# A change to a kernel

A Trainium2 kernel in raw Bass. Each change is traced through the code before it is run; then its result is given, and at the end why.

## The inputs

From the reference program:

~~~python
D_MODEL = 1024
BATCH = 1
SEQ = 1024
DEPTH = 2
D_MIX = D_MODEL
DN_HEADS = 4
DN_DK = 128
DN_DV = 128
DN_CONV = 4
DN_CHUNK = 64
DN_WIDTH = DN_HEADS * DN_DV
DN_KEY_WIDTH = DN_HEADS * DN_DK
GLA_HEADS = 4
GLA_DK = 64
GLA_DV = 128
GLA_GATE_RANK = 16
GLA_TAU = 16.0
GLA_CHUNK = 16
GLA_WIDTH = GLA_HEADS * GLA_DV
GLA_KEY_WIDTH = GLA_HEADS * GLA_DK
IN_SIZES = (DN_KEY_WIDTH, DN_KEY_WIDTH, DN_WIDTH,
            DN_WIDTH,
            DN_HEADS, DN_HEADS,
            GLA_KEY_WIDTH, GLA_KEY_WIDTH, GLA_WIDTH,
            GLA_WIDTH,
            GLA_GATE_RANK)
D_IN_PROJ = 3 * 512 + 512 + 4 + 4 + 256 + 256 + 512 + 512 + 16
DEEPNORM_ALPHA = (2.0 * DEPTH) ** 0.25
DEEPNORM_BETA = (8.0 * DEPTH) ** -0.25
NORM_EPS = 1e-6
GRID_W = 64
N_HEADS = 16
HEAD_DIM = D_MODEL // N_HEADS
NA_ROWS = 8
NA_COLS = 16
NA_QCOLS = NA_COLS
NA_KCOLS = 2 * NA_COLS
GQA_KV_HEADS = 4
GQA_GROUP = N_HEADS // GQA_KV_HEADS
Q_BLOCK = 128
ROPE_THETA = 10000.0
N_GROUPS = 4
TOP_K = 2
def setup_inputs(seed=0):
    out = dict(first_inputs(seed))
    for name, value in second_inputs(seed + 1).items():
        if name != "x":
            out[name + "_2"] = value
    return out
def setup_inputs(seed=0):
    import zlib
    import numpy as np
    out = dict(_drawn_inputs(seed))
    spreads = {}
    factors = {'gla_gate_b': 3.873,
     'dn_norm_g': 7.421,
     'gla_norm_g': 6.919,
     'ada_b_2': 4.082,
     'na_rpb_2': 8.0,
     'gqa_q_norm_2': 33.707,
     'gqa_k_norm_2': 28.215,
     'moe_b_group_2': 8.0,
     'moe_b_expert_2': 6.409}
    for name, (base, spread) in spreads.items():
        noise = np.random.default_rng([zlib.crc32(name.encode()), seed]).standard_normal(out[name].shape)
        drawn = base * np.exp(spread * noise) if base else spread * noise
        out[name] = __import__('jax').numpy.asarray(drawn.astype(out[name].dtype))
    for name, factor in factors.items():
        out[name] = (out[name] * factor).astype(out[name].dtype)
    return out
~~~

## The kernel

This version passes the check below. Parts that the changes do not touch are left out, as marked.

~~~python
import itertools
import numpy as np
import concourse.bass as bass
from concourse import mybir
F32 = mybir.dt.float32
I32 = mybir.dt.int32
ALU = mybir.AluOpType
ACT = mybir.ActivationFunctionType
AX = mybir.AxisListType
P = 128
SEQ = 1024
D = 1024
NT = SEQ // P
NK = D // P
HALF = 512
DEPTH = 2
ALPHA = (2.0 * DEPTH) ** 0.25
NEG = -1e30
NA_ROWS, NA_COLS, NA_KEY_ROWS, NA_KEY_COLS = 8, 16, 12, 32
NA_KEYS = NA_KEY_ROWS * NA_KEY_COLS
DN_HEADS, GLA_HEADS, DN_DK, GLA_DK, GLA_DV, RANK = 4, 4, 128, 64, 128, 16
# ... lines 22 to 60 left out
    for n, first in enumerate((np.maximum(column - 8, 0), column, np.minimum(column + 8, 16))):
        t[:, K_COLS + n * NA_KEY_COLS:K_COLS + (n + 1) * NA_KEY_COLS] = np.where((key >= first) & (key < first + 16), 0, NEG)
    key = i[:, :NA_KEY_ROWS]
    for n, first in enumerate((np.maximum(row - 4, 0), np.minimum(row, 4))):
# ... lines 65 to 75 left out
class Steps:
    def __init__(self, engine, semaphore):
        self.engine, self.semaphore, self.count = engine, semaphore, 0
    def settle(self, instruction):
        self.count += 1
        instruction.then_inc(self.semaphore, 1)
        self.engine.wait_ge(self.semaphore, self.count)
# ... lines 83 to 93 left out
    m.ps = nc.alloc_psum_tensor("ps", [P, 8, HALF], F32)
    m.const = sb("const", [P, K_WIDTH])
    m.x_tok = sb("x_tok", [P, NT, D])
    m.xT = sb("xT", [P, NK, SEQ])
    m.mixT = sb("mixT", [P, NK, SEQ])
    m.work = sb("work", [P, 20 * SEQ])
# ... lines 100 to 102 left out
def ones(m, rows=P):
    return m.const[0:rows, K_ONES:K_ONES + P]
def banks(m, b, rows=P):
# ... lines 106 to 114 left out
def more_memory(nc, m):
    def sb(name, shape, dt=F32):
        return nc.alloc_sbuf_tensor("sb_" + name, shape, dt)
    m.rows = sb("rows", [P, SEQ])
# ... lines 119 to 121 left out
    m.x_dram = nc.dram_tensor("scratch_x", [SEQ, D], F32, kind="Internal").ap()
    m.one, m.eps6, m.eps5 = sb("one", [P, 1]), sb("eps6", [P, 1]), sb("eps5", [P, 1])
# ... lines 124 to 128 left out
    m.mods = nc.dram_tensor("scratch_mods", [DEPTH, 6 * D], F32, kind="Internal").ap()
# ... lines 130 to 132 left out
    m.index = sb("index", [P, QUARTERS], I32)
# ... lines 134 to 136 left out
    m.spare = sb("spare", [P, 3 * HALF + 2 * HD + 512])
# ... lines 138 to 150 left out
MOD_PAIRS = (0, 1, 2, 3, 4, 6)
BEGUN_OUT, BEGUN_TILES = 6, 4
# ... lines 153 to 158 left out
        for name, bank in DELTA_PIECES if kind == DELTA else GATED_PIECES:
# ... lines 160 to 162 left out
def advance(work, n):
    for _ in range(n):
        next(work, None)
# ... lines 166 to 169 left out
def halves(ap):
    return [ap[:, half * HALF:(half + 1) * HALF] for half in range(2)]
SUB = P // 2
def diagonal(ap, block):
    rows = slice(block * SUB, (block + 1) * SUB)
# ... lines 175 to 187 left out
    b.X, b.XT, b.BT, b.T1 = unit[15], unit[16], unit[17:19], unit[19]
    b.wT, b.u, b.vn = b.BT[0], b.T1, b.X
    b.raw, b.kT, b.qT, b.vT = unit[20:23], unit[23], unit[24], unit[25]
# ... lines 191 to 196 left out
    b.beta_rows, b.rows, b.r_rows = (unit[n][:, at:at + QUARTER] for n, at in ((6, QUARTER), (19, 0), (19, QUARTER)))
# ... lines 198 to 222 left out
def hybrid_stage(nc, m, l, a):
# ... lines 224 to 241 left out
    x_back, z_silued, c_ready, upper_ready = (s[f"signal_{n}"] for n in range(71, 75))
# ... lines 243 to 257 left out
        bank, n = place[job, name]
# ... lines 259 to 261 left out
        bank, n = place[job, name]
# ... lines 263 to 267 left out
    with nc.Block() as block:
        @block.sync
        def _(sp):
# ... lines 271 to 280 left out
            if l == 0:
                sp.dma_start(m.const[:, 0:K_LEVEL], a["constants"][:, 0:K_LEVEL]).then_inc(first_constants, 16)
                for half in range(2):
                    tiles = slice(half * NT // 2, (half + 1) * NT // 2)
# ... lines 285 to 327 left out
            for job, kind in enumerate(JOBS[1:], 1):
                before = job - 1
                pairs = iter(range(len(MOD_PAIRS) * (job - 2), len(MOD_PAIRS) * (job - 1)) if job >= 2 else ())
# ... lines 331 to 366 left out
        def _(pe):
# ... lines 368 to 506 left out
            def norm_sums(job):
                first = norms_before[job]
# ... lines 509 to 675 left out
            first = prologue(0)
# ... lines 677 to 697 left out
        def _(act):
# ... lines 699 to 791 left out
            def norm_roots(job):
                first = norms_before[job]
# ... lines 794 to 901 left out
            first = prologue(0)
# ... lines 903 to 911 left out
        def _(pool):
            st = Steps(pool, s["pool_step"])
# ... lines 914 to 966 left out
        def _(dve):
            st = Steps(dve, s["dve_step"])
# ... lines 969 to 1043 left out
            def mix(job):
                first, g = norms_before[job], job - DN_HEADS
# ... lines 1046 to 1057 left out
            def modulate(j, slot):
# ... lines 1059 to 1109 left out
            def gated_body(j, work):
# ... lines 1111 to 1113 left out
                def exponent(n):
                    size = 2 * LEVELS[n]
                    blocks = B.rearrange("p (b n) -> p b n", n=size)
# ... lines 1117 to 1145 left out
                for i in range(n_levels + 1):
# ... lines 1147 to 1154 left out
                    if i == 4:
                        dve.tensor_tensor(chunks(b.k_dec), chunks(B)[:, :, P - 1:P].to_broadcast([P, NT, P]), chunks(B),
                                          ALU.subtract).then_inc(kd_diff, 1)
# ... lines 1158 to 1176 left out
            for n, (t, g) in enumerate(groups):
                if n % 2 == 0:
                    dve.wait_ge(turned_x, n + 1)
                    dve.tensor_copy(m.xT[:, 4 * g:4 * g + 4, t * P:(t + 1) * P], chunks(m.ps[:, n % 6, :])).then_inc(
# ... lines 1181 to 1203 left out
            first = prologue(0)
# ... lines 1205 to 1219 left out
    for dst, src in rows:
        sp.dma_start(dst, src.partition_broadcast(P)).then_inc(semaphore, 16)
def load_out_weights(sp, m, w_out, semaphore):
    for k in range(0, NK, 2):
        sp.dma_start(m.xT[:, k:k + 2, :], w_out[k * P:(k + 2) * P, :].rearrange("(k p) n -> p k n", p=P)).then_inc(
            semaphore, 16)
def out_stage(nc, m, ln_g, ln_b, eps, gate=None, modulate=None, x_store=None, background=None, begun=0):
# ... lines 1227 to 1236 left out
    with nc.Block() as block:
        @block.sync
        def _(sp):
            if gate is not None:
                load_rows(sp, [(gate_row, gate)], gate_loaded)
            load_rows(sp, [(g_row, ln_g), (b_row, ln_b)], rows_loaded)
            if modulate is not None:
                load_rows(sp, [(scale_row, modulate[1]), (shift_row, modulate[0])], shift_loaded)
            if background is not None:
                background(sp)
        @block.tensor
        def _(pe):
            def turn(n):
                pe.wait_ge(h_done if modulate is not None else x_done, n + 1)
                if n:
                    pe.wait_ge(copied, 2 * n)
                src = h[n % 3] if modulate is not None else m.x_tok[:, order[n], :]
                for half in range(2):
                    for k in range(4):
                        last = pe.transpose(m.ps[:, 6 + half, k * P:(k + 1) * P],
                                            src[:, (4 * half + k) * P:(4 * half + k + 1) * P], ident(m))
                    last.then_inc(turned, 1)
            for n, t in enumerate(order):
                if n >= 3:
                    pe.wait_ge(y_taken, n - 2)
                first = 0 if t == 0 else begun if t in part_of else 0
                for half in range(2):
                    for k in range(begun if t < BEGUN_TILES else 0, NK):
                        last = pe.matmul(m.ps[:, 2 * (n % 3) + half, :], m.mixT[:, k, t * P:(t + 1) * P],
                                         m.xT[:, k, half * HALF:(half + 1) * HALF],
                                         start=(k == first), stop=(k == NK - 1))
                last.then_inc(y_ready, 1)
                if n >= 2:
                    turn(n - 2)
            turn(NT - 2)
            turn(NT - 1)
        @block.scalar
        def _(act):
            def copy_out(n):
                t = order[n]
                for half in range(2):
                    act.wait_ge(turned, 2 * n + half + 1)
                    act.copy(m.mixT[:, 4 * half:4 * half + 4, t * P:(t + 1) * P],
                             chunks(m.ps[:, 6 + half, :])).then_inc(copied, 1)
            act.preload_act_table_set("natural_log_exp_and_others")
            for n, t in enumerate(order):
                root = m.cols[:, t:t + 1]
                act.wait_ge(var_ready, n + 1)
                act.activation(root, m.moments[:, t, 1:2], ACT.Ln, bias=eps[:]).then_inc(ln_ready, 1)
                act.wait_ge(ln_ready, n + 1)
                act.activation(root, root, ACT.Exp, scale=-0.5).then_inc(root_ready, 1)
                if n >= 2:
                    copy_out(n - 2)
                if x_store is not None:
                    act.wait_ge(x_done, n + 1)
                    act.dma_start(x_store[t * P:(t + 1) * P, :], m.x_tok[:, t, :]).then_inc(x_stored, 16)
            copy_out(NT - 2)
            copy_out(NT - 1)
            if x_store is not None:
                act.wait_ge(x_stored, 16 * NT)
        @block.vector
        def _(dve):
# ... lines 1299 to 1303 left out
            for n, t in enumerate(order):
# ... lines 1305 to 1327 left out
                dve.scalar_tensor_tensor(x, x, m.moments[:, t, 0:1], g_row, ALU.subtract, ALU.mult).then_inc(centred, 1)
# ... lines 1329 to 1341 left out
    m.xT, m.mixT = m.mixT, m.xT
HD = 64
GRID = 64
def relative_bias(sp, m, a):
    s = m.sem
    rows = m.work[0:120, 14 * SEQ:14 * SEQ + 2 * P].rearrange("p (j n) -> p j n", j=2)
# ... lines 1348 to 1351 left out
    zeros = m.work[0:NA_COLS, 14 * SEQ + HALF:14 * SEQ + HALF + 12 * NA_KEY_COLS]
    for first in (0, 244, 248, 252):
        sp.dma_start(m.bias_dram[:, first:first + 4, :, :].rearrange("c r t k -> c (r t k)"), zeros).then_inc(s["stored"], 16)
    with sp.Fori(0, NA_COLS) as i:
        for kind in range(3):
            dst = m.bias_dram[bass.ds((NA_COLS - 1) - i, 1), 4:244, kind, :]
            sp.dma_start(dst.rearrange("a (j p) k -> p (a j) k", p=120),
# ... lines 1359 to 1365 stand in the diff
BIAS_LOADS = 16 * NA_ROWS
MOVES = 16 * 16
OUT_BEGUN = ((0, 0, 6), (0, 1, 7), (1, 0, 2))
def neighbourhood_stage(nc, m, a):
    s = m.sem
    loaded = s["loaded_a"], s["loaded_b"], s["loaded_c"]
    bias_loaded, moved, masked = (s["loaded_d"], s["loaded_e"]), s["prefetched"], s["signal_0"]
# ... lines 1373 to 1379 stand in the diff
    at = [8 * SEQ]
    def take(n):
        at[0] += n
        assert at[0] <= 20 * SEQ
        return m.work[:, at[0] - n:at[0]]
    v_tiles = [take(16 * P).rearrange("p (g b n) -> p g b n", b=HALF_TILES, n=P) for _ in range(2)]
    bias = [take(6 * NA_KEYS).rearrange("p (h r n) -> p h r n", h=2, n=3 * NA_KEY_COLS) for _ in range(2)]
    prob = [[take(NA_KEYS) for _ in range(2)] for _ in range(2)]
    probT = take(2 * NA_KEYS).rearrange("p (h n) -> p h n", h=2)
# ... lines 1389 to 1394 stand in the diff
            def load_weights(j, pair):
                load_columns(sp, w[j], a["na_w_qkv_2"][0], pair * P + (2 - j) * D, P, loaded[j])
            def load_bias(u):
                pair, half = divmod(u, 2)
                for row in range(NA_ROWS):
                    first = 4 + pair * 30 + 7 - 4 * half - row
                    src = m.bias_dram[:, first:first + 30, :, :].rearrange("c (h r) t k -> c h (r t k)", h=2)
                    sp.dma_start(bias[u % 2][row * NA_COLS:(row + 1) * NA_COLS, :, :, :].rearrange("p h r n -> p h (r n)"),
                                 src[:, :, 0:3 * NA_KEYS]).then_inc(bias_loaded[u % 2], 16)
            def move_values(pair):
                tiles = v.rearrange("p (g e n) -> p e g n", e=2, n=P)
                for row in range(4):
                    for b, first in enumerate(NA_FIRST_KEY):
                        src = row % 2 * GRID + first
                        sp.dma_start(v_tiles[pair % 2][row * NA_KEY_COLS:(row + 1) * NA_KEY_COLS, :, b, :],
                                     tiles[src:src + NA_KEY_COLS, row // 2, :, :]).then_inc(moved, 16)
            for j in range(3):
                load_weights(j, 0)
            for pair in range(pairs):
                if pair:
                    sp.wait_ge(biased, 2 * NT * (pair - 1) + NT)
                load_bias(2 * pair)
                sp.wait_ge(projected, PIECES * pair + 2)
                if pair + 1 < pairs:
# ... lines 1419 to 1452 stand in the diff
                        for n in range(4 * NK):
                            t, k = 4 * j + n // NK, n % NK
                            last = pe.matmul(m.ps[:, bank, n // NK * P:(n // NK + 1) * P],
                                             m.xT[:, k, t * P:(t + 1) * P], w[0][:, k, :],
                                             start=(k == 0), stop=(k == NK - 1))
                            if n == 4 * NK - 1:
                                last.then_inc(projected, 1)
                            if n % 4 == 3:
                                yield
            def scores(i):
                pair, t = divmod(i, NT)
# ... lines 1464 to 1471 stand in the diff
                    last = pe.matmul(m.ps[:, head, 0:NA_KEYS].rearrange("p (r c) -> p r c", c=NA_KEY_COLS),
                                     q[pair % 2][d, t * P:(t + 1) * P],
                                     keys[:, 4 * half:4 * half + NA_KEY_ROWS,
                                          NA_FIRST_KEY[b]:NA_FIRST_KEY[b] + NA_KEY_COLS], start=True, stop=True)
                last.then_inc(scored, 1)
            def turn(i):
# ... lines 1478 to 1481 left out
                for head, done in enumerate((turned_a, turned_b)):
# ... lines 1483 to 1485 left out
                    last.then_inc(done, 1)
            def weigh(i):
                pair, t = divmod(i, NT)
                half, tile = divmod(t, HALF_TILES)
                blocks = NA_KEYS // P
# ... lines 1491 to 1502 left out
            def begin_out():
                pe.wait_ge(out_loaded, 16 * (NK // 2))
                for t, half, bank in OUT_BEGUN:
                    for k in range(pairs - 1):
                        pe.matmul(m.ps[:, bank, :], m.mixT[:, k, t * P:(t + 1) * P], m.xT[:, k, half * HALF:(half + 1) * HALF],
# ... lines 1508 to 1512 left out
            for i in range(count):
                pair, t = divmod(i, NT)
                if t == 0:
                    work = project(pair + 1) if pair + 1 < pairs else begin_out()
# ... lines 1517 to 1543 stand in the diff
                    p = prob[i % 2][head]
                    act.activation(p, p, ACT.Exp, bias=top[:, column(i, head)], scale=-1.0,
                                   accum_out=total[:, column(i, head)]).then_inc(exponent, 1)
            for piece in range(PIECES):
                evict(piece)
# ... lines 1549 to 1555 stand in the diff
                    for piece in range(done[0], done[1]):
                        evict(PIECES + piece)
                act.wait_ge(turned_a, i + 1)
                if i:
                    act.wait_ge(weighed, i)
                act.copy(probT[:, 0, :], m.ps[:, 3, 0:NA_KEYS]).then_inc(copied_a, 1)
# ... lines 1562 to 1570 stand in the diff
                tile = bias[u % 2][:, head, :, :]
                masks.settle(dve.scalar_tensor_tensor(tile, tile, -1.0, each_chunk(columns_of, NA_KEY_ROWS),
                                                      ALU.mult, ALU.subtract))
                masks.settle(dve.tensor_tensor(tile, tile, spread(rows, 3 * NA_KEY_COLS), ALU.subtract))
            def add_bias(i):
                pair, t = divmod(i, NT)
                half, b = divmod(t, HALF_TILES)
# ... lines 1578 to 1580 left out
                for head in range(2):
                    by_rows = [ap.rearrange("p (r c) -> p r c", c=NA_KEY_COLS) for ap in
                               (prob[i % 2][head], m.ps[:, head, 0:NA_KEYS])]
                    kind = slice(NA_KIND[b] * NA_KEY_COLS, (NA_KIND[b] + 1) * NA_KEY_COLS)
# ... lines 1585 to 1598 left out
            def finish(i):
                pair, t = divmod(i, NT)
                half, b = divmod(t, HALF_TILES)
                tokens = m.mixT[:, pair, half * HALF:(half + 1) * HALF].rearrange("p (r c) -> p r c", c=GRID)
                dve.wait_ge(weighed, i + 1)
                dve.tensor_copy(tokens[:, :, b * NA_COLS:(b + 1) * NA_COLS],
# ... lines 1605 to 1624 stand in the diff
ROPE_HALF = 16
def rope_table():
    t = np.arange(SEQ, dtype=np.int32)
    pos = np.stack([t // GRID, t % GRID], axis=-1).astype(np.float32)
# ... lines 1629 to 1635 left out
GQA_WIDE, GQA_BEGUN = (GROUP + 2) * HD, NT // 2
def first_bank(piece):
    return 4 + piece % NT if piece < GQA_BEGUN or NT <= piece < NT + 3 else piece - GQA_BEGUN if piece < NT else 7
# ... lines 1639 to 1667 left out
def load_group_weights(sp, weights, w, g, semaphores):
    for (dst, col, n), semaphore in zip(((slice(0, 4 * HD), g * 4 * HD, 4 * HD),
                                         (slice(4 * HD, 5 * HD), g * HD + D, HD),
                                         (slice(5 * HD, 6 * HD), g * HD + (D + KV_HEADS * HD), HD)), semaphores):
        load_columns(sp, w[:, :, dst], weights, col, n, semaphore)
def grouped_query_stage(nc, m, a):
    s = m.sem
    loaded, tables = s["loaded_a"], s["loaded_b"]
# ... lines 1676 to 1694 left out
    with nc.Block() as block:
        @block.sync
        def _(sp):
            sp.dma_start(gain_q, a["gqa_q_norm_2"][0].partition_broadcast(P)).then_inc(tables, 16)
            sp.dma_start(gain_k, a["gqa_k_norm_2"][0].partition_broadcast(P)).then_inc(tables, 16)
            sp.dma_start(rope, a["rope"].rearrange("(t p) n -> p t n", p=P)).then_inc(tables, 16)
            for g in range(1, KV_HEADS):
                sp.wait_ge(projected, GQA_PIECES * (g - 1) + NT - GQA_BEGUN)
                load_group_weights(sp, a["gqa_w_qkv_2"][0], w, g, (loaded,) * 3)
            sp.wait_ge(projected, GQA_PIECES * (KV_HEADS - 1) + NT - GQA_BEGUN)
            load_out_weights(sp, m, a["gqa_w_o_2"][0], s["stored"])
            sp.wait_ge(s["stored"], 16 * (NK // 2))
        @block.tensor
        def _(pe):
            def project(g):
                for n in range(GQA_PIECES):
                    piece = piece_number(g, n)
# ... lines 1712 to 1714 left out
                    if bank == 7:
                        pe.wait_ge(evicted, piece)
                    elif piece >= NT:
                        pe.wait_ge(evicted, piece - NT + 1)
                    if n == 0:
                        pe.wait_ge(loaded, 48 * g)
                    if n < NT:
                        for k in range(NK):
                            last = pe.matmul(m.ps[:, bank, 0:WIDE], m.xT[:, k, n * P:(n + 1) * P], w[:, k, :],
                                             start=(k == 0), stop=(k == NK - 1))
                            if k == NK - 1:
                                last.then_inc(projected, 1)
                            if k % 2 == 1:
                                yield
                    else:
# ... lines 1730 to 1737 left out
                        last.then_inc(projected, 1)
                        yield
            def scores(i):
# ... lines 1741 to 1743 left out
                if i == 0:
                    pe.wait_ge(evicted, GQA_EARLY)
                elif i == NT // 2:
                    pe.wait_ge(evicted, GQA_LATE_PIECE + 2)
                elif i % 16 == 0:
                    pe.wait_ge(evicted, GQA_PIECES * (g + 1))
# ... lines 1750 to 1777 left out
            first = project(0)
# ... lines 1779 to 1798 left out
        def _(act):
            def evict(g, n):
                piece = piece_number(g, n)
                if piece >= GQA_BEGUN:
                    act.wait_ge(projected, piece + 1 - GQA_BEGUN)
                if n < NT:
                    act.copy(raw[:, n, :], m.ps[:, first_bank(piece), 0:WIDE]).then_inc(evicted, 1)
                    if n % half_tiles == half_tiles - 1:
                        half = n // half_tiles
                        tiles = slice(half * half_tiles, (half + 1) * half_tiles)
                        act.wait_ge(evicted, GQA_PIECES * g + n + 1)
# ... lines 1810 to 1816 left out
                        else:
                            act.activation(square, raw[:, tiles, 0:n_norm * HD], ACT.Square).then_inc(squared, 1)
                else:
                    half, j = divmod(n - NT, 3) if g else FIRST_TURNS[n - NT]
                    dst = q[g % 2][j] if j < 2 else k2[g % 2]
                    act.copy(dst[:, half * HALF:(half + 1) * HALF], m.ps[:, first_bank(piece), :]).then_inc(evicted, 1)
            def take_root(g, half):
                act.wait_ge(summed, 2 * g + half + 1)
                roots = root_heads[:, :, QUERIES] if (g, half) == (0, 1) else root_heads
                act.activation(roots, roots, ACT.Ln, bias=m.eps6[:], scale=1.0 / HD).then_inc(s["signal_19"], 1)
# ... lines 1827 to 1856 left out
            for i in range(count):
                g, n = divmod(i, 16)
                more = g + 1 < KV_HEADS
                units = sum(sum(units_of(g, before)) for before in range(n))
                done = [pieces_done(units + x) for x in (0, units_of(g, n)[0], sum(units_of(g, n)))]
# ... lines 1862 to 1878 left out
        def rotate(engine, st, g, half, of=slice(0, n_norm)):
            tiles = slice(half * half_tiles, (half + 1) * half_tiles)
# ... lines 1881 to 1910 left out
        def _(pool):
            st = Steps(pool, s["pool_step"])
            pool.wait_ge(scaled, 1)
            rotate(pool, st, 0, 1, QUERIES)
            for g in range(1, KV_HEADS):
                for half in range(2):
                    rotate(pool, st, g, half)
        @block.vector
        def _(dve):
# ... lines 1920 to 1946 left out
            st = Steps(dve, s["dve_step"])
# ... lines 1948 to 1980 left out
N_GROUPS, PER_GROUP, N_EXPERTS, D_EXPERT, TOP_K = 4, 8, 32, 512, 2
# ... lines 1982 to 1989 left out
N_BLOCKS = N_FIXED + OVERFLOW
# ... lines 1991 to 2001 left out
def blocks_in_turn():
# ... lines 2003 to 2005 left out
    while wide or middle or narrow:
        ahead = strips - 3 * len(order)
        of = narrow if ahead > 0 and len(narrow) > 1 else wide or middle or narrow if ahead < 0 else middle or wide or narrow
# ... lines 2009 to 2013 left out
    for w, block in enumerate(order):
# ... lines 2015 to 2021 left out
def out_route_stage(nc, m, l, a, ln_g, ln_b, gate, modulate, x_affine=None, begun=()):
# ... lines 2023 to 2029 left out
    early, late, last = (["early", 0], ["late", 0], ["last", 0])
# ... lines 2031 to 2040 left out
    top_g, g_id, first, prob, den = (take(late, NT, 1) for _ in range(5))
    prod, chosen, key = take(late, NT * N_EXPERTS), take(late, NT, PER_GROUP), take(late, NT, PER_GROUP)
    top_e, e_loc, e2 = take(late, NT, 2), take(late, NT, 2), take(late, NT, 1)
    pairs = TOP_K * NT
# ... lines 2045 to 2049 left out
    larger, before = take(late, N_EXPERTS, N_EXPERTS), take(early, N_EXPERTS)
    blocks = take(last, pairs, N_BLOCKS)
# ... lines 2052 to 2066 left out
    with nc.Block() as block:
# ... lines 2068 to 2157 left out
        def _(act):
            def copy_out(t):
                for half in range(2):
                    act.wait_ge(turned, 2 * t + half + 1)
                    act.copy(m.mixT[:, 4 * half:4 * half + 4, t * P:(t + 1) * P],
                             chunks(m.ps[:, 6 + half, :])).then_inc(copied, 1)
            act.preload_act_table_set("natural_log_exp_and_others")
            for t in range(NT):
                root = m.cols[:, t:t + 1]
                act.wait_ge(var_ready, t + 1)
                act.activation(root, m.moments[:, t, 1:2], ACT.Ln, bias=m.eps5[:]).then_inc(ln_ready, 1)
                act.wait_ge(ln_ready, t + 1)
                act.activation(root, root, ACT.Exp, scale=-0.5).then_inc(root_ready, 1)
                if t:
                    copy_out(t - 1)
            copy_out(NT - 1)
            for n, part in enumerate((diff, e2)):
                act.wait_ge(exp_in, n + 1)
                act.activation(part, part, ACT.Exp).then_inc(exp_out, 1)
        @block.gpsimd
        def _(pool):
            pool.iota(tokens_i, pattern=[[P, NT]], base=0, channel_multiplier=1).then_inc(tokens_made, 1)
            pool.wait_ge(slots_ready, 1)
            pool.wait_ge(h_stored, 16 * NT)
            for g in range(strips_of(0)):
                gather_strip(pool, m, experts.x[0][:, g, :], m.slots[:, g, 0:1]).then_inc(gathered, 16)
            pool.wait_ge(gathered, 16 * strips_of(0))
        @block.vector
        def _(dve):
            st = Steps(dve, s["dve_step"])
# ... lines 2188 to 2348 left out
    m.xT, m.mixT = m.mixT, m.xT
# ... lines 2350 to 2364 left out
    here, other, work = (t.rearrange("p a n -> p (a n)") for t in (turned_place[:], other_place[:], m.work[:].unsqueeze(1)))
# ... lines 2366 to 2390 left out
    def strip_sums(bank, rows=slice(0, P)):
# ... lines 2392 to 2430 left out
    def _(act):
        for n in range(n_blocks):
            act.wait_ge(up_ready, n + 1)
            if n >= 2:
                act.wait_ge(h_turned, n - 1)
            act.activation(b.act[n % 2][:, 0:strips[n], :], strip_sums(2 + 2 * (n % 2))[:, 0:strips[n], 0:P], ACT.Silu).then_inc(silued, 1)
# ... lines 2437 to 2475 left out
def experts_stage(nc, m, a, l, gate, ln_rows=(), columns=()):
# ... lines 2477 to 2485 left out
    with nc.Block() as block:
# ... lines 2487 to 2531 left out
        def _(pool):
            def scatter(n):
                pool.wait_ge(y_copied, n + 1)
                at = TURNS[n]
                for g in range(strips_of(at)):
                    scatter_strip(pool, m, b.y[n % 2][:, g, :], m.targets[:, g, at:at + 1]).then_inc(scattered[n % 2], 16)
            ahead = 5
            for n in range(1, N_FIXED):
                if n >= 2:
                    pool.wait_ge(x_turned, n - 1)
                at = TURNS[n]
                for g in range(strips_of(at)):
                    gather_strip(pool, m, b.x[n % 2][:, g, :], m.slots[:, g, at:at + 1]).then_inc(gathered[n % 2], 16)
                if n >= ahead:
                    scatter(n - ahead)
            for n in range(N_FIXED - ahead, N_FIXED):
                scatter(n)
            for n in range(N_FIXED - 2, N_FIXED):
                pool.wait_ge(scattered[n % 2], strips_before(n))
        def loaded(n, part, half):
# ... lines 2552 to 2559 left out
        expert_engines(nc, m, block, b, [strips_of(at) for at in TURNS], WEIGHTS, loaded,
                       lambda n: (gathered[n % 2], strips_before(n)), lambda n: (scattered[n % 2], strips_before(n)))
    end_stage(nc, m)
    overflow_blocks = nc.values_load(m.overflow[0:1, OVERFLOW:OVERFLOW + 1], min_val=0, max_val=OVERFLOW)
    with nc.If(overflow_blocks > 0):
        with nc.Fori(0, OVERFLOW) as o:
            with nc.If(overflow_blocks > o):
                with nc.Block() as block:
                    @block.sync
                    def _(sp):
                        expert = sp.value_load(m.overflow[0:1, bass.ds(o, 1)], min_val=0, max_val=N_EXPERTS - 1)
                        load_expert(sp, m, a, l, b, 0, expert, (gate_up_loaded[0], down_loaded[0]))
                    @block.gpsimd
                    def _(pool):
                        pool.tensor_copy(m.index[:].unsqueeze(2), m.slots[:, :, bass.ds(o + N_FIXED, 1)]).then_inc(s["pool_step"], 1)
                        pool.wait_ge(s["pool_step"], 1)
                        for g in range(QUARTERS):
                            gather_strip(pool, m, b.x[0][:, g, :], m.index[:, g:g + 1]).then_inc(m.pool_dma[l]["gathered_more"], 16)
                        pool.wait_ge(m.pool_dma[l]["gathered_more"], (o + 1) * 16 * QUARTERS)
                        pool.sem_inc(tokens_ready, 1)
                        pool.tensor_copy(m.index[:].unsqueeze(2), m.targets[:, :, bass.ds(o + N_FIXED, 1)]).then_inc(s["pool_step"], 1)
                        pool.wait_ge(s["pool_step"], 2)
                        pool.wait_ge(y_copied, 1)
                        for g in range(QUARTERS):
                            scatter_strip(pool, m, b.y[0][:, g, :], m.index[:, g:g + 1]).then_inc(
                                m.pool_dma[l]["scattered_more"], 16)
                        pool.wait_ge(m.pool_dma[l]["scattered_more"], (o + 1) * 16 * QUARTERS)
# ... lines 2587 to 2592 left out
def combine_stage(nc, m, l, out=None, first_weights=None):
# ... lines 2594 to 2598 left out
    ln_g, ln_b, shift, scale = [m.cols2[:, 8 * n:8 * n + 8] for n in range(4)]
# ... lines 2600 to 2605 left out
    with nc.Block() as block:
        @block.sync
        def _(sp):
            for t in range(NT):
                sp.dma_start(y_both[t], m.y_dram[t * TOP_K * P:(t + 1) * TOP_K * P, :].rearrange(
                    "(p c) d -> p (c d)", c=TOP_K)).then_inc(y_loaded[t], 16)
            if out is None:
                load_group_weights(sp, first_weights, group_buffers(m).w, 0, first_loaded)
                for loaded in first_loaded:
                    sp.wait_ge(loaded, 16)
            if out is not None:
                for t in range(NT):
                    sp.wait_ge(x_done, t + 1)
                    sp.dma_start(out[t * P:(t + 1) * P, :], m.x_tok[:, t, :]).then_inc(out_stored, 16)
                sp.wait_ge(out_stored, 16 * NT)
        @block.tensor
        def _(pe):
            if out is not None:
                return
            w = group_buffers(m).w
            def turn(t):
                pe.wait_ge(normed, t + 1)
                if t >= 2 and t % 2 == 0:
                    pe.wait_ge(copied_a, ACT_TURNED * (t // 2))
                    pe.wait_ge(copied_b, (NK - ACT_TURNED) * (t // 2))
                for k in range(NK):
                    last = pe.transpose(m.ps[:, k // 2, k % 2 * 2 * P + t % 2 * P:k % 2 * 2 * P + (t % 2 + 1) * P],
                                        m.x_tok[:, t, k * P:(k + 1) * P], ident(m))
                last.then_inc(turned, 1)
            def begin_projection(n):
                for loaded in first_loaded:
                    pe.wait_ge(loaded, 16)
                pe.wait_ge(copied_a, ACT_TURNED * (n // 2 + 1))
                pe.wait_ge(copied_b, (NK - ACT_TURNED) * (n // 2 + 1))
                for k in range(NK):
                    pe.matmul(m.ps[:, 4 + n, 0:GQA_WIDE], m.xT[:, k, n * P:(n + 1) * P], w[:, k, :],
                              start=(k == 0), stop=(k == NK - 1))
            for t in range(3):
                turn(t)
            for n in range(GQA_BEGUN):
                begin_projection(n)
                turn(3 + n)
            turn(NT - 1)
# ... lines 2649 to 2652 left out
        def _(act):
# ... lines 2654 to 2660 left out
            def moments(t):
                act.wait_ge(x_mixed, t + 1)
                act.activation(scrap, m.x_tok[:, t, :], ACT.Copy, accum_out=x_sum[:, t:t + 1]).then_inc(x_summed, 1)
# ... lines 2664 to 2688 left out
        def _(dve):
            st = Steps(dve, s["dve_step"])
# ... lines 2691 to 2721 left out
            if out is None:
# ... lines 2723 to 2725 left out
                dve.tensor_tensor(shift, shift, ln_b, ALU.add).then_inc(columns_ready, 1)
# ... lines 2727 to 2746 left out
def program(nc, a, out):
    m = make_memory(nc)
    more_memory(nc, m)
    mods = [[m.mods[l, n * D:(n + 1) * D] for n in range(6)] for l in range(DEPTH)]
    for l in range(DEPTH):
        hybrid_stage(nc, m, l, a)
        if l + 1 < DEPTH:
# ... lines 2754 to 2760 stand in the diff
        else:
            grouped_query_stage(nc, m, a)
        x_affine = (a["ln_g_2"][l - 1, 1], a["ln_b_2"][l - 1, 1]) if l else None
        out_route_stage(nc, m, l, a, a["ln_g_2"][l, 0], a["ln_b_2"][l, 0], mods[l][2], mods[l][3:5], x_affine,
                        begun=OUT_BEGUN if l % 2 == 0 else ())
        ln_rows = a["ln_g_2"][l, 1], a["ln_b_2"][l, 1]
        if l + 1 < DEPTH:
            experts_stage(nc, m, a, l, mods[l][5], columns=(*ln_rows, *mods[l + 1][0:2]))
            combine_stage(nc, m, l, first_weights=a["gqa_w_qkv_2"][0])
        else:
            experts_stage(nc, m, a, l, mods[l][5], ln_rows)
            combine_stage(nc, m, l, out=out[0])
INPUTS = ["x", "w_in", "conv_w", "dn_a_log", "dn_dt_bias", "gla_gate_w2", "gla_gate_b", "dn_norm_g", "gla_norm_g",
          "w_out", "ln_g", "ln_b", "c_2", "ada_w_2", "ada_b_2", "ln_g_2", "ln_b_2", "na_w_qkv_2", "na_rpb_2",
# ... lines 2775 to 2789 left out
~~~

## The check

Each version is built for the chip and then run in the instruction-level simulator with its race detector on. The run must end, and the outputs must be finite and agree with the reference within bounds. A version can fail by a data race, a semaphore race, a deadlock, NaN or inf, wrong values, a read of memory that it has not written, or a refusal by the build. The simulator fills memory that was never written with NaN and refuses most reads of bytes that still belong to an earlier tile.

## Change 1, to the kernel above

~~~diff
--- before.py
+++ after.py
@@ -1359,7 +1359,14 @@
                          rows[:, :, bass.ds(i + (48 - 8 * kind), NA_KEY_COLS)]).then_inc(s["stored"], 16)
     sp.wait_ge(s["stored"], 16 * (3 * NA_COLS + 4))
 NA_STEPS = NT * (D // P)
-PIECES = 6
+PIECES = 9
+UNITS = [(3, 2), (3, 3)] * (NT // 2)
+P1, P6, P2, P7, P5, P4, P3 = range(2, PIECES)
+ACT_READS, DVE_READS = (0, 1, P1, P2), (P6, P7, P5, P4, P3)
+def pieces_after(units):
+    return units // 8 if units < 16 else 2 + (units - 16) // 4
+def block_of(xT, token_half, k_half):
+    return xT[:, k_half * NK // 2:(k_half + 1) * NK // 2, token_half * HALF:(token_half + 1) * HALF]
 HALF_TILES = GRID // NA_COLS
 NA_FIRST_KEY = (0, 8, 24, 32)
 NA_KIND = (0, 1, 1, 2)
@@ -1373,7 +1380,12 @@
     out_loaded = s["stored"]
     (projected, evicted, scored, biased, exponent, inverted, normalised, turned_a, turned_b, copied_a, copied_b,
      weighed, finished) = (s[f"signal_{n}"] for n in range(1, 14))
+    added, x_sums_ready, w_sums_ready, x_back = (s[f"signal_{n}"] for n in range(14, 18))
     pairs, count = D // P, NA_STEPS
+    blocks = [m.spare[:, n * HALF:(n + 1) * HALF].rearrange("p (k n) -> p k n", n=P) for n in range(3)]
+    base = m.spare[:, 3 * HALF:4 * HALF]
+    A11, A12, A21, A22 = (block_of(m.xT, n // 2, n % 2) for n in range(4))
+    S1, S2, S3, S4 = (m.x_tok[:, 2 * n:2 * n + 2, :].rearrange("p a (b n) -> p (a b) n", n=HALF) for n in range(4))
     w = [m.work[:, j * SEQ:(j + 1) * SEQ].rearrange("p (k n) -> p k n", k=NK) for j in range(3)]
     q, kT = ([m.work[:, (3 + 2 * j + n) * SEQ:(4 + 2 * j + n) * SEQ] for n in range(2)] for j in range(2))
     v = m.work[:, 7 * SEQ:8 * SEQ]
@@ -1389,6 +1401,11 @@
     top, total, inverse = m.cols[:, 0:32], m.cols[:, 32:64], m.cols2[:, 0:32]
     def column(i, head):
         return slice(2 * (i % 16) + head, 2 * (i % 16) + head + 1)
+    def done_by(pair, t):
+        units = sum(sum(of) for of in UNITS[:t])
+        return [PIECES * pair + pieces_after(n) for n in (units, units + UNITS[t][0], units + sum(UNITS[t]))]
+    B11, B21, B12, B22 = (w[1 + n // 2][:, n % 2 * NK // 2:(n % 2 + 1) * NK // 2, :] for n in range(4))
+    T1, (T2, T3, T4) = B12, blocks
     with nc.Block() as block:
         @block.sync
         def _(sp):
@@ -1419,34 +1436,50 @@
                     load_weights(0, pair + 1)
                 if pair >= 2:
                     sp.wait_ge(weighed, NT * (pair - 1))
-                sp.wait_ge(evicted, PIECES * pair + 2)
+                sp.wait_ge(evicted, len(ACT_READS) * pair + 2)
                 move_values(pair)
-                sp.wait_ge(projected, PIECES * pair + 4)
-                if pair + 1 < pairs:
-                    load_weights(1, pair + 1)
                 if pair:
                     sp.wait_ge(biased, 2 * NT * pair)
                 load_bias(2 * pair + 1)
-                sp.wait_ge(projected, PIECES * pair + 6)
+                sp.wait_ge(projected, PIECES * (pair + 1))
                 if pair + 1 < pairs:
-                    load_weights(2, pair + 1)
+                    for j in range(1, 3):
+                        load_weights(j, pair + 1)
             load_out_weights(sp, m, a["na_w_o_2"][0], out_loaded)
+            for t in range(NT):
+                sp.dma_start(m.x_tok[:, t, :], m.x_dram[t * P:(t + 1) * P, :]).then_inc(x_back, 16)
             sp.wait_ge(out_loaded, 16 * (NK // 2))
+            sp.wait_ge(x_back, 16 * NT)
         @block.tensor
         def _(pe):
+            factors = {P1: (B11, A11), P2: (B21, A12), P3: (B22, S4), P4: (T4, A22), P5: (T1, S1), P6: (T2, S2), P7: (T3, S3)}
+            def wait_bank(piece):
+                if piece >= 2:
+                    pair, j = divmod(piece - 2, PIECES)
+                    if j in ACT_READS:
+                        pe.wait_ge(evicted, len(ACT_READS) * pair + ACT_READS.index(j) + 1)
+                    else:
+                        pe.wait_ge(added, len(DVE_READS) * pair + DVE_READS.index(j) + 1)
             def project(pair):
                 for j in range(PIECES):
-                    piece, bank = PIECES * pair + j, 6 + j % 2
-                    if piece >= 2:
-                        pe.wait_ge(evicted, piece - 1)
-                    if j % 2 == 0:
-                        pe.wait_ge(loaded[j // 2], 16 * (pair + 1))
+                    piece = PIECES * pair + j
+                    bank = 6 + piece % 2
+                    wait_bank(piece)
+                    if j == 0:
+                        pe.wait_ge(loaded[0], 16 * (pair + 1))
+                    elif j == P1:
+                        pe.wait_ge(loaded[1], 16 * (pair + 1))
+                    elif j == P6:
+                        pe.wait_ge(w_sums_ready, pair + 1)
+                        if pair == 0:
+                            pe.wait_ge(x_sums_ready, 4)
                     if j >= 2:
-                        for k in range(NK):
-                            last = pe.matmul(m.ps[:, bank, :], w[j // 2][:, k, :],
-                                             m.xT[:, k, j % 2 * HALF:(j % 2 + 1) * HALF],
-                                             start=(k == 0), stop=(k == NK - 1))
-                            if k == NK - 1:
+                        of_w, of_x = factors[j]
+                        for k in range(NK // 2):
+                            last = pe.matmul(m.ps[:, bank, :], of_w[:, k, :], of_x[:, k, :],
+                                             start=(k == 0 and j not in (P2, P4, P3)),
+                                             stop=(k == NK // 2 - 1), skip_group_check=j in (P2, P4, P3))
+                            if k == NK // 2 - 1:
                                 last.then_inc(projected, 1)
                             yield
                     else:
@@ -1464,8 +1497,9 @@
                 half, b = divmod(t, HALF_TILES)
                 if i:
                     pe.wait_ge(biased, 2 * i)
-                if b == 0:
-                    pe.wait_ge(evicted, PIECES * pair + 5 + half)
+                if t == 0:
+                    pe.wait_ge(evicted, len(ACT_READS) * (pair + 1))
+                    pe.wait_ge(added, len(DVE_READS) * (pair + 1))
                 for head in range(2):
                     d = slice(64 * head, 64 * head + 64)
                     keys = kT[pair % 2][d, :].rearrange("p (r c) -> p r c", c=GRID)
@@ -1517,27 +1551,29 @@
                 if i + 1 < count:
                     scores(i + 1)
                 if pair + 1 < pairs or t >= 3:
-                    advance(work, 3 if pair + 1 < pairs else 2)
+                    advance(work, UNITS[t][0] if pair + 1 < pairs else 2)
                 turn(i)
                 if pair + 1 < pairs or t >= 3:
-                    advance(work, 3 if t < NT - 1 else 4)
+                    advance(work, UNITS[t][1] if pair + 1 < pairs else 3 if t < NT - 1 else 4)
                 weigh(i)
         @block.scalar
         def _(act):
             def evict(piece):
                 pair, j = divmod(piece, PIECES)
-                half = slice(j % 2 * HALF, (j % 2 + 1) * HALF)
-                src = m.ps[:, 6 + j % 2, :]
+                if j not in ACT_READS:
+                    return
+                src = m.ps[:, 6 + piece % 2, :]
                 if j == 0 and pair:
                     act.wait_ge(moved, MOVES * pair)
                 act.wait_ge(projected, piece + 1)
                 if j < 2:
-                    act.copy(v[:, half], src).then_inc(evicted, 1)
-                elif j < 4:
-                    act.copy(kT[pair % 2][:, half], src).then_inc(evicted, 1)
+                    act.copy(v[:, j * HALF:(j + 1) * HALF], src).then_inc(evicted, 1)
+                elif j == P1:
+                    if pair:
+                        act.wait_ge(added, len(DVE_READS) * pair)
+                    act.copy(base, src).then_inc(evicted, 1)
                 else:
-                    act.mul(q[pair % 2][:, half].rearrange("p (b r c) -> p r b c", b=HALF_TILES, c=NA_COLS),
-                            src.rearrange("p (r b c) -> p r b c", b=HALF_TILES, c=NA_COLS), -HD ** -0.5).then_inc(evicted, 1)
+                    act.copy(kT[pair % 2][:, 0:HALF], src).then_inc(evicted, 1)
             def exp(i):
                 for head in range(2):
                     act.wait_ge(biased, 2 * i + head + 1)
@@ -1549,7 +1585,7 @@
             exp(0)
             for i in range(count):
                 pair, t = divmod(i, NT)
-                done = [PIECES * pair + (6 * t + n) // 8 for n in (0, 3, 6)]
+                done = done_by(pair, t)
                 if i + 1 < count:
                     exp(i + 1)
                 if pair + 1 < pairs:
@@ -1562,9 +1598,42 @@
                 if pair + 1 < pairs:
                     for piece in range(done[1], done[2]):
                         evict(PIECES + piece)
+        @block.gpsimd
+        def _(pool):
+            st = Steps(pool, s["pool_step"])
+            for pair in range(pairs):
+                for j in range(1, 3):
+                    pool.wait_ge(loaded[j], 16 * (pair + 1))
+                st.settle(pool.tensor_scalar(w[2], w[2], -HD ** -0.5, None, ALU.mult))
+                st.settle(pool.tensor_tensor(T3, B22, B12, ALU.subtract))
+                st.settle(pool.tensor_tensor(T1, B12, B11, ALU.subtract))
+                st.settle(pool.tensor_tensor(T2, B22, T1, ALU.subtract))
+                pool.tensor_tensor(T4, B21, T2, ALU.subtract).then_inc(w_sums_ready, 1)
         @block.vector
         def _(dve):
             masks = Steps(dve, masked)
+            def add(piece):
+                pair, j = divmod(piece, PIECES)
+                if j not in DVE_READS:
+                    return
+                first = len(DVE_READS) * pair
+                src = m.ps[:, 6 + piece % 2, :]
+                rows = lambda ap: ap.rearrange("p (r b c) -> p r b c", b=HALF_TILES, c=NA_COLS)
+                tiles = [each.rearrange("p (b r c) -> p r b c", b=HALF_TILES, c=NA_COLS) for each in halves(q[pair % 2])]
+                dve.wait_ge(projected, piece + 1)
+                if j == P6:
+                    dve.wait_ge(evicted, len(ACT_READS) * pair + 3)
+                    dve.tensor_tensor(base, base, src, ALU.add).then_inc(added, 1)
+                elif j == P7:
+                    dve.wait_ge(added, first + 1)
+                    dve.tensor_tensor(tiles[1], rows(base), rows(src), ALU.add).then_inc(added, 1)
+                elif j == P5:
+                    dve.wait_ge(added, first + 2)
+                    dve.tensor_tensor(tiles[1], tiles[1], rows(src), ALU.add).then_inc(added, 1)
+                elif j == P4:
+                    dve.tensor_tensor(kT[pair % 2][:, HALF:], base, src, ALU.add).then_inc(added, 1)
+                else:
+                    dve.tensor_tensor(tiles[0], rows(base), rows(src), ALU.add).then_inc(added, 1)
             columns_of = m.const[:, K_COLS:K_COLS + 3 * NA_KEY_COLS]
             def mask(u, head):
                 rows = m.const[:, K_ROWS + u % 2 * NA_KEY_ROWS:K_ROWS + (u % 2 + 1) * NA_KEY_ROWS]
@@ -1605,20 +1674,36 @@
                                 m.ps[:, 5, 0:P].rearrange("p (r c) -> p r c", c=NA_COLS)).then_inc(finished, 1)
             def wait_bias(u):
                 dve.wait_ge(bias_loaded[u % 2], BIAS_LOADS * (u // 2 + 1))
+            dve.tensor_tensor(S1, A21, A22, ALU.add).then_inc(x_sums_ready, 1)
+            dve.wait_ge(x_sums_ready, 1)
+            dve.tensor_tensor(S2, S1, A11, ALU.subtract).then_inc(x_sums_ready, 1)
+            dve.tensor_tensor(S3, A11, A21, ALU.subtract).then_inc(x_sums_ready, 1)
+            dve.wait_ge(x_sums_ready, 2)
+            dve.tensor_tensor(S4, A12, S2, ALU.subtract).then_inc(x_sums_ready, 1)
             wait_bias(0)
             mask(0, 0)
             mask(0, 1)
+            for piece in range(PIECES):
+                add(piece)
             add_bias(0)
             normalise(0)
             for i in range(count):
                 u, b = divmod(i, HALF_TILES)
+                pair, t = divmod(i, NT)
+                done = done_by(pair, t)
                 if i + 1 < count:
                     add_bias(i + 1)
                     normalise(i + 1)
                 if u + 1 < 2 * pairs and b in (1, 2):
                     wait_bias(u + 1)
                     mask(u + 1, b - 1)
+                if pair + 1 < pairs:
+                    for piece in range(done[0], done[1]):
+                        add(PIECES + piece)
                 copy_out(i)
+                if pair + 1 < pairs:
+                    for piece in range(done[1], done[2]):
+                        add(PIECES + piece)
                 finish(i)
     end_stage(nc, m)
 KV_HEADS, GROUP = 4, 4
@@ -2754,7 +2839,7 @@
             out_stage(nc, m, a["ln_g"][l], a["ln_b"][l], m.eps6, x_store=m.x_dram, begun=BEGUN_OUT,
                       background=lambda sp: relative_bias(sp, m, a))
         else:
-            out_stage(nc, m, a["ln_g"][l], a["ln_b"][l], m.eps6, modulate=mods[0][0:2], begun=BEGUN_OUT)
+            out_stage(nc, m, a["ln_g"][l], a["ln_b"][l], m.eps6, modulate=mods[0][0:2], x_store=m.x_dram, begun=BEGUN_OUT)
     for l in range(DEPTH):
         if l % 2 == 0:
             neighbourhood_stage(nc, m, a)
~~~

### Trace

1. The hunks in order.
   - Constants: PIECES 6 to 9, P1..P3 = 2..8, ACT_READS, DVE_READS, UNITS, `pieces_after`, `block_of`.
   - Stage setup: signals 14 to 17, three `blocks` and `base` in `m.spare`, S1..S4 in `m.x_tok`, A blocks in `m.xT`.
   - `done_by`, the B blocks in w[1] and w[2], T1 in place of B12.
   - SP: waits renumbered, w[1] and w[2] loaded after the whole pair, `m.x_tok` reloaded from `m.x_dram` on `x_back`.
   - PE: banks 6 + piece % 2, `wait_bank`, factors, accumulating P2, P4, P3.
   - PE scores: one wait at t == 0 on `evicted` and `added`.
   - PE loop: advance counts from UNITS.
   - ACT: evicts only j = 0, 1, P1, P2. Its `done` comes from `done_by`.
   - Pool: new block scaling w[2] and forming T1..T4.
   - DVE: `add`, the S sums, calls in prologue and loop.
   - Program: the second `out_stage` gains `x_store`.

2. Constants. `P1, P6, P2, P7, P5, P4, P3 = range(2, PIECES)` gives P1=2, P6=3, P2=4, P7=5, P5=6, P4=7, P3=8. ACT_READS is (0,1,2,4) and DVE_READS is (3,5,6,7,8), both in issue order. A pair yields 2×8 times for v and 7×4 for the products, 44 in all. UNITS sums to 4×(5+6) = 44. The total agrees.

3. Is the algebra right? With `C = A B`, w[1] as k and w[2] as scaled q: S1=A21+A22, S2=S1-A11, S3=A11-A21, S4=A12-S2, T1=B12-B11, T2=B22-T1, T3=B22-B12, T4=B21-T2.
   - k half 0 = P1+P2, accumulated in one bank.
   - `base` = P1+P6.
   - q half 1 = base+P7+P5.
   - k half 1 = base+(P7+P4), with T4 holding the sign.
   - q half 0 = base+(P5+P3).
   These are the Winograd sums, so the values would be right.

4. Setup sizes. `m.spare` has 1536+128+512 = 2176 columns and `base` ends at 2048. Each S view is [P,4,512], covering two x_tok rows. Each fits.

5. SP, weights. w[0] is reloaded after projected 9·pair+2, past both v pieces. w[1] and w[2] are reloaded after 9·(pair+1), past every product. Pool's reads of w precede `w_sums_ready`, which PE awaits before P6, so that same count covers them. Pool rewrites T2..T4 for the next pair only after the new `loaded[j]`, hence after the old products. Closed.

6. SP, x_tok. The reload follows the last pair's projected 72, so every read of S1..S4 has completed. SP ends on `x_back` 128. `m.x_dram` was written by the second `out_stage`, whose ACT waits for `x_stored` 128. That store waits for `x_done`; its increment in the modulate case is in left-out lines, and no guess rests on it.

7. PE banks. Does each piece wait for the reader of the piece two before it?
   - j=2 waits evicted 4p+1, j=3 evicted 4p+2, j=4 evicted 4p+3.
   - j=5 waits added 5p+1, j=6 evicted 4p+4, j=7 added 5p+2, j=8 added 5p+3.
   - Next pair: j=0 waits added 5p+4 and j=1 added 5p+5.
   P2 runs with start=False in P1's bank: pieces 9p+2 and 9p+4 share parity. The Trainium skill's PSUM page says a matmul without `first_mm` adds where the bit is set, and no start=True lands in that bank between them. P4 on P7 (9p+5, 9p+7) and P3 on P5 (9p+6, 9p+8) follow the same pattern. The reader of the first product is awaited each time, so no bank conflict arises.

8. PE scores. The new lines are `if t == 0:`, then `pe.wait_ge(evicted, len(ACT_READS) * (pair + 1))` and `pe.wait_ge(added, len(DVE_READS) * (pair + 1))`. At i=0 the needs are evicted 4 and added 5. DVE adds all of pair 0 before `add_bias(0)`, consistent with a prologue that projects pair 0 whole; the PE prologue lines are left out. At i=8 the pair is 1, so evicted 8 and added 10 are needed. Which pieces of pair 1 has PE issued by then?

9. PE loop by hand. At t=0 of pair 0, `work = project(1)`. Each step runs `scores(i + 1)` first, then `advance(work, UNITS[t][0])`, `turn(i)`, `advance(work, UNITS[t][1])`, `weigh(i)`.
   - After t=0: 5 units. After t=1: 11. After t=2: 16, both v pieces done.
   - After t=3: 22. After t=4: 27. After t=5: 33. After t=6: 38.
   At i=7 the first instructions come from `scores(8)`, before either advance of t=7. Units issued are 38, and `pieces_after(38)` = 2 + 22//4 = 7. Complete pieces are j=0..6, that is up to P5, with two matmuls of P4 also issued.

10. Can `added` reach 10? Pair 0 gives 5. In pair 1, DVE can add P6, P7 and P5, giving 8. The next, P4, executes `dve.wait_ge(projected, piece + 1)` with piece = 9+7 = 16, so it needs projected 17. PE has incremented `projected` for pieces 0..15, so it stands at 16. The missing matmuls come from the advances of i=7, behind the wait for added 10 in PE's own program. P3 is behind it as well. PE waits for DVE and DVE waits for PE.
   `evicted` reaches 8 through P2, so only `added` blocks.

11. Could unseen code advance the work in between? The text runs from `work = project(pair + 1) ...` straight into `if i + 1 < count: scores(i + 1)` and the advances. No other advance stands between them. The replaced wait asked for 6·pair+5 at t=0. With 42 of 48 units issued, 42//8 = 5 pieces were done, exactly enough, and the sixth was asked for only at t=4. The new wait asks for all nine at t=0 and loses that staging.

12. ACT and DVE. ACT copies P1 into `base` only after added 5·pair, so the old base is free. DVE's P6 waits evicted 4·pair+3, P7 waits added first+1, and P5 waits first+2 for its in-place sum. Every `tensor_tensor` here has at most one PSUM input, as the Trainium skill's PSUM page requires. The views have three free dims, r, b, c. S2 waits for S1 and S4 for S2. These close.

13. Pool. It touches only SBUF. Each dependent step passes through `settle`, and T3 reads B12 before T1 overwrites it. T4 carries `w_sums_ready`. No stale read is found.

14. Weighing. Sums, banks, weight reuse and the x_tok reload close. The one fault is the order in PE's program: at i=7, `scores(8)` waits for added 10 while P4 and P3 of pair 1 are issued only after it, and `added` stops at 8. It does not depend on timing, since no other engine can supply those products. No earlier race was found; the unseen `x_done` increment, if missing, would only add another hang. The forecast is a deadlock at the first crossing from pair 0 to pair 1.

Verdict before the run: it deadlocks (chance of passing: 3 in 100).

### Result

The version deadlocked.

~~~text
DeadlockException: Deadlock detected!
simulate(): machine quiescent with 29 timeline(s) still parked — deadlock:
  Core 0: ACT waits for DVE, DVE waits for ACT.
  The program has branches, so an instruction said to be still to come may never run.
  Core 0: ACT is stuck at I-12936 (Activation, kernel.py:1581): signal_4 (Sem118) is 16 and must be >= 17. DVE I-38347 (ISA, kernel.py:1654) would add 1, but comes 2 instructions after I-13668, where DVE is stuck; 211 more instructions would add to it.
  Core 0: DVE is stuck at I-13668 (EventSemaphore, 
~~~

## Trying a fix

Steps 8 to 10 found it. ACT's `signal_4` (`biased`), 16 against 17, is `exp(8)` waiting for DVE's `add_bias(8)`, hence for `scores(8)`, whose `added` wait needs 10 but gets 8. The text is cut at DVE's semaphore, likely `scored`. Tile 0 needs P3, so `UNITS` must place all 44 units before i=7.

~~~diff
--- before.py
+++ after.py
@@ -1361,5 +1361,5 @@
 NA_STEPS = NT * (D // P)
 PIECES = 9
-UNITS = [(3, 2), (3, 3)] * (NT // 2)
+UNITS = [(3, 3)] * (NT - 2) + [(4, 4), (0, 0)]
 P1, P6, P2, P7, P5, P4, P3 = range(2, PIECES)
 ACT_READS, DVE_READS = (0, 1, P1, P2), (P6, P7, P5, P4, P3)
~~~

36 units are issued by the end of t=5, and t=6 adds P4 and P3, at 40 and 44. `done_by` moves ACT and DVE alike: DVE adds P4 before `copy_out(6)` and P3 before `finish(6)`, so `added` reaches 10 before `scores(8)`. Earlier bank waits still find their readers in earlier windows. Later pairs meet the weight reloads sooner; those counts also close. Wrong values or a race in the unseen lines remain the main risk. Chance of passing: 77 in 100.

The patched version passed the check.

The pass confirms the cure for the simulator; nothing was run on a chip. The new `UNITS` still sums to 44 and leaves every piece of the change in place. What it gives up is overlap: at t=7, `(0, 0)` leaves no projection beside `turn` and `weigh`, and t=6 carries eight units. No hunk was proven alone.

## Why change 1 failed

The deciding rule comes from the code: an engine's instructions run in program order, and a wait must not need work issued behind it. Before the change the staged wait kept to it: at each first tile of a half it asked only for pieces that the earlier advances had completed.

A chip would hang too (not run): the Trainium skill's page on debugging hangs names unsatisfiable semaphore waits as a cause.

The trace in hindsight. The forecast was right. Steps 9 and 10 decided it; their counts of 38 units, 7 pieces, projected 16 and added 8 against 10 hold on recount.

Step 10 is false in "The next, P4, executes `dve.wait_ge(projected, piece + 1)`". At i=7 the code places `add_bias(8)` before `add(16)`, and biased 16 shows that Vector had not got past it. The adds stop at 8 all the same.

The trace also left out ACT, which the message shows stuck in `exp(8)`. The printed part of the message names only ACT and DVE, and says that DVE waits for ACT. That DVE was held by PE's `scores(8)` is read from the code, and the wait lines of `add_bias` are left out. Step 8 leaned on the left-out prologue; biased 16 confirms that it finished. Step 6 left open the unseen `x_done` increment in the second `out_stage`. `program` emits `neighbourhood_stage` after both `out_stage` calls, and ACT had reached it, so that wait was met in the simulator; the patched version, which passed, met it as well.

To carry over. When a staged wait on a pipelined projection is merged into one wait at the start of a pair, count the pieces the producing engine has issued before that wait in its own program. Either issue all that the wait counts before it, or keep the wait staged: order the pieces so that whatever is still missing is what the consumer needs last, and wait for it only there.
